# First RMSNorm: the 1/rms scaling moves into the TensorE transpose and the adaLN shift into the ScalarE copy

A Trainium2 kernel in raw Bass, reviewed for correctness before it was run.

## The reference

~~~python
import jax, jax.numpy as jnp
from jax import lax
import numpy as np
D_MODEL = 2048
BATCH = 1
SEQ = 256
DEPTH = 1
ATT_HEADS = 16
ATT_KV_HEADS = 2
ATT_HEAD_DIM = 64
ATT_WIDTH = ATT_HEADS * ATT_HEAD_DIM
ATT_KV_WIDTH = ATT_KV_HEADS * ATT_HEAD_DIM
WINDOW = 128
ATT_BLOCK = 128
ROPE_DIM = ATT_HEAD_DIM // 4
ROPE_THETA = 500000.0
M_HEADS = 4
M_QK_DIM = 128
M_V_DIM = 256
M_QK_WIDTH = M_HEADS * M_QK_DIM
M_WIDTH = M_HEADS * M_V_DIM
M_CHUNK = 64
CONV_WIDTH = 4
D_FF = 5632
NORM_EPS = 1e-6
NEG_INF = -1e30
N_MOD = 9
PROJ_SIZES = (ATT_WIDTH, ATT_KV_WIDTH, ATT_KV_WIDTH,
              2 * M_QK_WIDTH, M_WIDTH,
              M_HEADS, M_HEADS, M_WIDTH,
              2 * D_MODEL)
PROJ_OUT = sum(PROJ_SIZES)
kernel_name = "hybrid_swa_mlstm_macaron_adaln"
def _split_cols(t, sizes):
    idx = np.cumsum(sizes)[:-1].tolist()
    return jnp.split(t, idx, axis=-1)
def _rmsnorm(x, g):
    x32 = x.astype(jnp.float32)
    y = x32 * lax.rsqrt(jnp.mean(x32 * x32, axis=-1, keepdims=True) + NORM_EPS)
    return y.astype(x.dtype) * g
def _modulate(x, shift, scale):
    return x * (1 + scale) + shift
def _swiglu(x, w_in, w_out):
    a, b = jnp.split(x @ w_in, 2, axis=-1)
    return (jax.nn.silu(a) * b) @ w_out
def _partial_rope(x, positions):
    half = ROPE_DIM // 2
    inv_freq = jnp.power(ROPE_THETA, -jnp.arange(half, dtype=jnp.float32) * 2.0 / ROPE_DIM)
    ang = positions.astype(jnp.float32)[..., None] * inv_freq
    cos, sin = jnp.cos(ang)[:, :, None, :], jnp.sin(ang)[:, :, None, :]
    xr = x[..., :ROPE_DIM].astype(jnp.float32)
    x1, x2 = xr[..., :half], xr[..., half:]
    rot = jnp.concatenate([x1 * cos - x2 * sin, x2 * cos + x1 * sin], axis=-1)
    return jnp.concatenate([rot.astype(x.dtype), x[..., ROPE_DIM:]], axis=-1)
def _sliding_window_attention(q, k, v, sinks):
    B, T, Hq, hd = q.shape
    nb = T // ATT_BLOCK
    G = Hq // ATT_KV_HEADS
    qb = q.reshape(B, nb, ATT_BLOCK, ATT_KV_HEADS, G, hd)
    def band(t):
        tp = jnp.pad(t, ((0, 0), (ATT_BLOCK, 0), (0, 0), (0, 0)))
        prev = tp[:, :T].reshape(B, nb, ATT_BLOCK, ATT_KV_HEADS, hd)
        cur = t.reshape(B, nb, ATT_BLOCK, ATT_KV_HEADS, hd)
        return jnp.concatenate([prev, cur], axis=2)
    kb, vb = band(k), band(v)
    s = jnp.einsum('bnqhgd,bnkhd->bnhgqk', qb, kb,
                   preferred_element_type=jnp.float32) * (hd ** -0.5)
    qi = jnp.arange(ATT_BLOCK)[:, None] + ATT_BLOCK
    kj = jnp.arange(2 * ATT_BLOCK)[None, :]
    band_ok = (kj <= qi) & (kj > qi - WINDOW)
    blk_ok = (jnp.arange(nb)[:, None, None] > 0) | (kj[None] >= ATT_BLOCK)
    mask = band_ok[None] & blk_ok
    s = jnp.where(mask[None, :, None, None], s, NEG_INF)
    sink = sinks.astype(jnp.float32).reshape(1, 1, ATT_KV_HEADS, G, 1, 1)
    m = jnp.maximum(jnp.max(s, axis=-1, keepdims=True), sink)
    p = jnp.exp(s - m)
    denom = jnp.sum(p, axis=-1, keepdims=True) + jnp.exp(sink - m)
    o = jnp.einsum('bnhgqk,bnkhd->bnqhgd', (p / denom).astype(v.dtype), vb)
    return o.reshape(B, T, Hq * hd)
def _causal_conv(x, w, b):
    C = x.shape[-1]
    y = lax.conv_general_dilated(x, w[:, None, :].astype(x.dtype), window_strides=(1,),
                                 padding=((CONV_WIDTH - 1, 0),),
                                 dimension_numbers=('NWC', 'WIO', 'NWC'),
                                 feature_group_count=C)
    return y + b
def _mlstm_chunkwise(q, k, v, i_pre, f_pre):
    B, T, H, dk = q.shape
    dv = v.shape[-1]
    L = M_CHUNK
    nc = T // L
    f32 = jnp.float32
    def chunks(t):
        return jnp.moveaxis(t.astype(f32).reshape(B, nc, L, H, -1), 3, 1)
    qc = chunks(q)
    kc = chunks(k) * (dk ** -0.5)
    vc = chunks(v)
    ig = jnp.moveaxis(i_pre.astype(f32).reshape(B, nc, L, H), 3, 1)
    logf = jax.nn.log_sigmoid(jnp.moveaxis(f_pre.astype(f32).reshape(B, nc, L, H), 3, 1))
    bcum = jnp.cumsum(logf, axis=-1)
    b_last = bcum[..., -1]
    g = b_last[..., None] - bcum + ig
    g_max = jnp.max(g, axis=-1)
    w = jnp.exp(g - g_max[..., None])
    C_loc = jnp.einsum('bhcl,bhcld,bhcle->bhcde', w, kc, vc)
    n_loc = jnp.einsum('bhcl,bhcld->bhcd', w, kc)
    def step(carry, inp):
        C, n, m = carry
        Cl, nl, gm, bl = inp
        m_new = jnp.maximum(bl + m, gm)
        a = jnp.exp(bl + m - m_new)
        s = jnp.exp(gm - m_new)
        C_new = a[..., None, None] * C + s[..., None, None] * Cl
        n_new = a[..., None] * n + s[..., None] * nl
        return (C_new, n_new, m_new), (C, n, m)
    init = (jnp.zeros((B, H, dk, dv), f32), jnp.zeros((B, H, dk), f32),
            jnp.full((B, H), NEG_INF, f32))
    xs = (jnp.moveaxis(C_loc, 2, 0), jnp.moveaxis(n_loc, 2, 0),
          jnp.moveaxis(g_max, 2, 0), jnp.moveaxis(b_last, 2, 0))
    _, (C_in, n_in, m_in) = lax.scan(step, init, xs)
    C_in = jnp.moveaxis(C_in, 0, 2)
    n_in = jnp.moveaxis(n_in, 0, 2)
    m_in = jnp.moveaxis(m_in, 0, 2)
    a_log = bcum + m_in[..., None]
    D = bcum[..., :, None] - bcum[..., None, :] + ig[..., None, :]
    causal = jnp.tril(jnp.ones((L, L), dtype=bool))
    D = jnp.where(causal, D, NEG_INF)
    m_t = jnp.maximum(a_log, jnp.max(D, axis=-1))
    inter = jnp.exp(a_log - m_t)
    qk = jnp.einsum('bhctd,bhcsd->bhcts', qc, kc) * jnp.exp(D - m_t[..., None])
    num = (inter[..., None] * jnp.einsum('bhctd,bhcde->bhcte', qc, C_in)
           + jnp.einsum('bhcts,bhcse->bhcte', qk, vc))
    den = inter * jnp.einsum('bhctd,bhcd->bhct', qc, n_in) + jnp.sum(qk, axis=-1)
    h = num / jnp.maximum(jnp.abs(den), jnp.exp(-m_t))[..., None]
    return jnp.moveaxis(h, 1, 3).reshape(B, T, H * dv).astype(v.dtype)
def _head_rmsnorm(h, g):
    B, T, _ = h.shape
    return _rmsnorm(h.reshape(B, T, M_HEADS, M_V_DIM), 1).reshape(B, T, M_WIDTH) * g
def _hybrid_mixer(u, positions, w_in, conv_w, conv_b, b_igate, b_fgate, sinks,
                  mlstm_norm_g, w_att_up, w_mlstm_up, w_out):
    B, T, _ = u.shape
    proj = u @ w_in
    aq, ak, av, mqk, mv, mi, mf, mo, gates = _split_cols(proj, PROJ_SIZES)
    q = _partial_rope(aq.reshape(B, T, ATT_HEADS, ATT_HEAD_DIM), positions)
    k = _partial_rope(ak.reshape(B, T, ATT_KV_HEADS, ATT_HEAD_DIM), positions)
    v = av.reshape(B, T, ATT_KV_HEADS, ATT_HEAD_DIM)
    y_att = _sliding_window_attention(q, k, v, sinks) @ w_att_up
    mqk = jax.nn.silu(_causal_conv(mqk, conv_w, conv_b))
    mq, mk = jnp.split(mqk, 2, axis=-1)
    hm = _mlstm_chunkwise(mq.reshape(B, T, M_HEADS, M_QK_DIM),
                          mk.reshape(B, T, M_HEADS, M_QK_DIM),
                          mv.reshape(B, T, M_HEADS, M_V_DIM),
                          mi + b_igate, mf + b_fgate)
    hm = _head_rmsnorm(hm, mlstm_norm_g) * jax.nn.sigmoid(mo)
    y_m = hm @ w_mlstm_up
    g_att, g_m = jnp.split(jax.nn.sigmoid(gates), 2, axis=-1)
    return (g_att * y_att + g_m * y_m) @ w_out
def setup_inputs(seed: int = 0) -> dict:
    key = jax.random.key(seed)
    ks = jax.random.split(key, 24)
    f32 = jnp.float32
    D = D_MODEL
    def nrm(k, shape, scale):
        return jax.random.normal(k, shape, f32) * scale
    x = nrm(ks[0], (BATCH, SEQ, D), 1.0)
    c = nrm(ks[1], (BATCH, D), 1.0)
    offset = jax.random.randint(ks[2], (BATCH, 1), 0, 4096, dtype=jnp.int32)
    positions = (offset + jnp.arange(SEQ, dtype=jnp.int32)[None, :]).astype(jnp.int32)
    return {
        'x': x,
        'c': c,
        'positions': positions,
        'w_ada': nrm(ks[3], (DEPTH, D, N_MOD * D), 0.5 * D ** -0.5),
        'b_ada': nrm(ks[4], (DEPTH, N_MOD * D), 0.02),
        'norm1_g': 1.0 + nrm(ks[5], (DEPTH, D), 0.02),
        'ffn1_w_in': nrm(ks[6], (DEPTH, D, 2 * D_FF), D ** -0.5),
        'ffn1_w_out': nrm(ks[7], (DEPTH, D_FF, D), D_FF ** -0.5),
        'norm2_g': 1.0 + nrm(ks[8], (DEPTH, D), 0.02),
        'w_in': nrm(ks[9], (DEPTH, D, PROJ_OUT), D ** -0.5),
        'conv_w': nrm(ks[10], (DEPTH, CONV_WIDTH, 2 * M_QK_WIDTH), CONV_WIDTH ** -0.5),
        'conv_b': nrm(ks[11], (DEPTH, 2 * M_QK_WIDTH), 0.02),
        'b_igate': nrm(ks[12], (DEPTH, M_HEADS), 0.1),
        'b_fgate': jnp.linspace(3.0, 6.0, M_HEADS, dtype=f32)[None, :] + nrm(ks[13], (DEPTH, M_HEADS), 0.1),
        'sinks': nrm(ks[14], (DEPTH, ATT_HEADS), 1.0),
        'mlstm_norm_g': 1.0 + nrm(ks[15], (DEPTH, M_WIDTH), 0.02),
        'w_att_up': nrm(ks[16], (DEPTH, ATT_WIDTH, D), ATT_WIDTH ** -0.5),
        'w_mlstm_up': nrm(ks[17], (DEPTH, M_WIDTH, D), M_WIDTH ** -0.5),
        'w_out': nrm(ks[18], (DEPTH, D, D), D ** -0.5),
        'norm3_g': 1.0 + nrm(ks[19], (DEPTH, D), 0.02),
        'ffn2_w_in': nrm(ks[20], (DEPTH, D, 2 * D_FF), D ** -0.5),
        'ffn2_w_out': nrm(ks[21], (DEPTH, D_FF, D), D_FF ** -0.5),
        'final_g': 1.0 + nrm(ks[22], (D,), 0.02),
    }
def reference(x, c, positions, w_ada, b_ada, norm1_g, ffn1_w_in, ffn1_w_out, norm2_g,
              w_in, conv_w, conv_b, b_igate, b_fgate, sinks, mlstm_norm_g, w_att_up,
              w_mlstm_up, w_out, norm3_g, ffn2_w_in, ffn2_w_out, final_g):
    h = x
    cond = jax.nn.silu(c)
    for l in range(DEPTH):
        mod = cond @ w_ada[l] + b_ada[l]
        sh1, sc1, gt1, sh2, sc2, gt2, sh3, sc3, gt3 = [m[:, None, :] for m in jnp.split(mod, N_MOD, axis=-1)]
        u = _modulate(_rmsnorm(h, norm1_g[l]), sh1, sc1)
        h = h + 0.5 * gt1 * _swiglu(u, ffn1_w_in[l], ffn1_w_out[l])
        u = _modulate(_rmsnorm(h, norm2_g[l]), sh2, sc2)
        h = h + gt2 * _hybrid_mixer(u, positions, w_in[l], conv_w[l], conv_b[l], b_igate[l],
                                    b_fgate[l], sinks[l], mlstm_norm_g[l], w_att_up[l],
                                    w_mlstm_up[l], w_out[l])
        u = _modulate(_rmsnorm(h, norm3_g[l]), sh3, sc3)
        h = h + 0.5 * gt3 * _swiglu(u, ffn2_w_in[l], ffn2_w_out[l])
    return _rmsnorm(h, final_g)
_drawn_inputs = setup_inputs
def setup_inputs(seed=0):
    import zlib
    import numpy as np
    out = dict(_drawn_inputs(seed))
    spreads = {}
    factors = {'b_ada': 3.692,
     'norm1_g': 8.0,
     'norm2_g': 8.0,
     'conv_b': 200.0,
     'b_igate': 200.0,
     'sinks': 64.0,
     'mlstm_norm_g': 173.365,
     'norm3_g': 24.266,
     'final_g': 22.374,
     'conv_w': 4.383}
    for name, (base, spread) in spreads.items():
        noise = np.random.default_rng([zlib.crc32(name.encode()), seed]).standard_normal(out[name].shape)
        drawn = base * np.exp(spread * noise) if base else spread * noise
        out[name] = __import__('jax').numpy.asarray(drawn.astype(out[name].dtype))
    for name, factor in factors.items():
        out[name] = (out[name] * factor).astype(out[name].dtype)
    return out
~~~

## The kernel before

This version passed the check below.

Parts that the change does not touch are left out, as marked.

~~~python
from contextlib import ExitStack
import numpy as np
import concourse.bass as bass
from concourse import mybir
F32 = mybir.dt.float32
F32R = mybir.dt.float32r
I32 = mybir.dt.int32
ALU = mybir.AluOpType
ACT = mybir.ActivationFunctionType
AX = mybir.AxisListType
P = 128
NC = 512
RING = 4
ADA_RING = 4
ADA_W = 1024
EPS = 1e-6
NEG = -1e30
ROPE_THETA = 500000.0
WINDOW = 128
TWO_PI_A = 6.28125
TWO_PI_B = float(np.float32(np.floor((2 * np.pi - 6.28125) * 2 ** 20) / 2 ** 20))
TWO_PI_C = float(2 * np.pi - 6.28125 - TWO_PI_B)
ROUND_MAGIC = 12582912.0
# ... lines 24 to 26 left out
def build(nc, x, c, positions, w_ada, b_ada, norm1_g, ffn1_w_in, ffn1_w_out, norm2_g, w_in,
          conv_w, conv_b, b_igate, b_fgate, sinks, mlstm_norm_g, w_att_up, w_mlstm_up, w_out,
          norm3_g, ffn2_w_in, ffn2_w_out, final_g, out):
    T, D = x.shape[1], x.shape[2]
    TT = T // P
    KD = D // P
    FF = ffn1_w_out.shape[1]
    HQ = sinks.shape[1]
    ATT = w_att_up.shape[1]
    HD = ATT // HQ
    MH = b_igate.shape[1]
    MW = w_mlstm_up.shape[1]
    MV = MW // MH
    MQK2 = conv_w.shape[2]
    DK = MQK2 // (2 * MH)
    CONV = conv_w.shape[1]
    KVW = (w_in.shape[2] - ATT - MQK2 - 2 * MW - 2 * MH - 2 * D) // 2
    KV = KVW // HD
    OK = ATT
    OV = OK + KVW
    OM = OV + KVW
    OMV = OM + MQK2
    OI = OMV + MW
    OF = OI + MH
    OO = OF + MH
    OG = OO + MW
    ROT = HD // 4
    HALF = ROT // 2
    assert TT == 2 and KD == 16 and DK == P and WINDOW == P and MV == 2 * P and KV == 2
    PARTS = (4, 4, 3)
# ... lines 57 to 74 left out
    REST_W = OG - 8 * NC
    ADA = {"start0": ("pair", 0), "start1": ("pair", 2), "ffn1_in0": ("pair", 4), "ffn1_out0": ("one", 6),
# ... lines 77 to 99 left out
    GROUPS_AT = {3: (0, 1, 2), 4: (3,), 5: (4,), 6: (5,), 7: (6, 7)}
    FIRST_AT = {0: (0, 1), 1: (2,), 2: (3,), 8: (4, 5), 9: (6,), 10: (7,)}
    FIRST_TILES = {5: range(4), 6: (4, 5), 7: (6, 7)}
    START1_TILES = {0: range(2), 1: range(2, 5), 2: range(5, 8), 3: range(8, 10), 4: range(10, 13),
                    5: range(13, 16), 6: range(16, 19), 7: range(19, 32)}
    OUT_AT = {1: (0, 1), 3: (2,), 4: (3,), 5: (4,), 6: (5,), 7: (6, 7)}
    FIRST_CHUNKS = (0, 1, 4, 5, 2, 3, 6, 7)
    ROW = (0, 2, 1, 3, *range(4, 18))
    SH1, SC1, GT1, SH2, SC2, GT2, SH3, SC3, GT3 = range(9)
    with ExitStack() as ctx:
        def sb(name, shape, dt=F32):
            return ctx.enter_context(nc.sbuf_tensor(name, shape, dt))
        def psum(name, shape):
            return ctx.enter_context(nc.psum_tensor(name, shape, F32))
        def sem(name):
            return ctx.enter_context(nc.semaphore(name))
        h = sb("h", [P, TT, D])
        with nc.sbuf_tensor("raw", [P, RING, 4, NC], F32) as raw:
# ... lines 118 to 122 left out
        def shared(*groups):
            out = []
            for g in groups:
                with ExitStack() as inner:
                    out.append([inner.enter_context(nc.sbuf_tensor(*t)) for t in g])
# ... lines 128 to 162 left out
        with ExitStack() as inner:
            hid_hi = inner.enter_context(nc.sbuf_tensor("hid_hi", [P, KD, T], F32R))
            hid_lo = inner.enter_context(nc.sbuf_tensor("hid_lo", [P, KD, T], F32R))
            pad = inner.enter_context(nc.sbuf_tensor("pad", [P, 1024], F32))
            gt_row = inner.enter_context(nc.sbuf_tensor("gt_row", [P, D], F32))
            fin_row = inner.enter_context(nc.sbuf_tensor("fin_row", [P, D], F32))
# ... lines 169 to 257 left out
        PAR = {}
# ... lines 259 to 268 left out
        NPAR = sum(r[1] for r in par_rows)
        assert NPAR <= P
        bada_rows = b_ada.rearrange("a (k p) -> (a k) p", p=P)
        NB = 9 * KD
# ... lines 273 to 290 left out
        def _(sp):
            for src, n, row in par_rows:
                sp.dma_start(par_in[row:row + n, :], src).then_inc(params_in, 16)
            sp.dma_start(bada_in[:, 0, :], bada_rows[0:P, :]).then_inc(params_in, 16)
            sp.dma_start(bada_in[0:NB - P, 1, :], bada_rows[P:NB, :]).then_inc(params_in, 16)
            def load_ada(name, i, j):
# ... lines 297 to 302 left out
                sp.dma_start(ada_w[:, j % ADA_RING, :],
                             wada[:, bass.ds(kt, 1), ROW[half_row] * ADA_W:(ROW[half_row] + 1) * ADA_W])\
                    .then_inc(ada_in[j % ADA_RING], 16)
            def load(ph, i, j, src, kn, w=NC):
                cidx = ph.c0 + ph.per * i + j
                if not (isinstance(cidx, int) and cidx < RING):
                    sp.wait_ge(unit_used, 2 * (cidx - (RING - 1)))
                sp.dma_start(raw[:, j % RING, 0:kn, 0:w], src).then_inc(raw_in[j % RING], 16)
            def ffn_chunk(name, i, g, pos, j):
                src = w_ffn_in[int(name[3])][:, (j % 4) * 4:(j % 4) * 4 + 4, bass.ds(g * NC + (j // 4) * FF, NC)]
                load(plan[name], i, pos, src, 4)
            sp.dma_start(pos_i[:, :], positions.rearrange("a (t p) -> (a p) t", p=P),
                         allow_slow_non_contiguous=True).then_inc(rows_in, 16)
            sp.dma_start(sink_row[:, :], sinks.broadcast_to([P, HQ])).then_inc(rows_in, 16)
            sp.dma_start(gb_row[:, 0, :], b_igate.broadcast_to([P, MH])).then_inc(rows_in, 16)
            sp.dma_start(gb_row[:, 1, :], b_fgate.broadcast_to([P, MH])).then_inc(rows_in, 16)
            sp.dma_start(h[:, :, :], x_tok).then_inc(x_in, 16)
            over(sp, 4, lambda i, first: [load_ada("start0", i, j) for j in range(8)])
            for pos in range(4):
                ffn_chunk("ffn1_in0", 0, 0, pos, FIRST_CHUNKS[pos])
            over(sp, 4, lambda i, first: [load_ada("start1", i, j) for j in range(8)])
            def load_ffn(f):
                g0 = 0
                for p, ng in enumerate(PARTS):
                    name = f"ffn{f}_in{p}"
                    def ffn_in(i, first, name=name, g0=g0):
                        for j in range(8):
                            if first and name == "ffn1_in0":
# ... lines 331 to 339 left out
                    name = f"ffn{f}_out{p}"
                    def ffn_out(b, first, name=name, g0=g0, ng=ng):
                        for j in range(4):
                            src = w_ffn_out[f][:, g0 * 4 + j * ng:g0 * 4 + (j + 1) * ng, bass.ds(b * NC, NC)]
# ... lines 344 to 412 left out
        def _(pe):
            def unit(ph, i, j, half, k0, n, a_hi, a_lo, bank, start, stop, w=NC):
                u = 2 * (ph.c0 + ph.per * i + j) + half
                pe.wait_ge(lo_done, u + 1)
                for kk in range(n):
                    w_hi = hi[:, (2 * j + half) % 4, kk, 0:w]
                    w_lo = lo[:, j % RING, 2 * half + kk, 0:w]
                    for tt in range(TT):
# ... lines 421 to 424 left out
                        mm = pe.matmul(ps, a_lo[:, k0 + kk, tok], w_hi, start=False,
                                       stop=stop and kk == n - 1)
                mm.then_inc(unit_used, 1)
            def transposes(nb):
                pe.wait_ge(nat_ok, nb + 1)
                for b in (0, 1):
                    for ft in (0, 1):
                        for tt in range(TT):
                            mm = pe.transpose(px[:, b, ft * T + tt * P:ft * T + (tt + 1) * P],
                                              buf_b[:, tt, (2 * b + ft) * P:(2 * b + ft + 1) * P], ident[:, :])
                    mm.then_inc(nat_tr, 1)
            def flush(half_row):
                e = flush_no(half_row)
# ... lines 438 to 441 left out
                if first > 2 * GT1 + 1:
                    pe.wait_ge(gt_ok, 8 if first > 14 else 4)
                for s in range(8 * halves):
                    mm = pe.matmul(pm[:, s:s + 1], ada_acc[:, (first + s // 8) % 2, (s % 8) * P:(s % 8 + 1) * P],
                                   ones[:, 0:1], start=True, stop=True)
                mm.then_inc(flushed, 1)
            def gate_rows(n):
                pe.wait_ge(gt_diag, n + 1)
                for q in range(4):
                    if q >= 2:
                        pe.wait_ge(gt_ok, 4 * n + q - 1)
                    pe.matmul((pr, pm)[q % 2][:, :], ones[:, :], gt_row[:, q * NC:(q + 1) * NC],
                              start=True, stop=True).then_inc(gt_mm, 1)
            def in_body(ph, i, first, nat, turn_group=None, g0=0, step=None):
                if turn_group:
                    turn_group(0)
# ... lines 458 to 460 left out
                for n_, (j, half, k0, n) in enumerate(units(8, 4)):
                    if n_ == 8:
                        if nat and not first:
                            transposes(ph.nat0 + i - 1)
                        if not nat:
                            pe.wait_ge(pb_free, ph.b0 + i)
                        elif first and ph.b0 > 0:
                            pe.wait_ge(pb_free, ph.b0)
                    if step:
                        step(n_)
                    if turn_group and n_ < 8:
                        pe.wait_ge(xt_lo, g0 + n_ + 1)
                    unit(ph, i, j, half, k0 % KD, n, act_hi, act_lo, pa if n_ < 8 else pb, n_ % 8 == 0, n_ % 8 == 7)
                    if turn_group and n_ < 6:
                        turn_group(n_ + 2)
            def out_phase(ph, kn, nat_last, gate=None):
                for b in range(4):
                    bank, free, use0 = (pa, pa_free, ph.a0) if b % 2 == 0 else (pb, pb_free, ph.b0)
                    if b == 1 and gate is not None:
                        gate_rows(gate)
                    pe.wait_ge(free, use0 + b // 2)
                    for j, half, k0, n in units(4, kn):
                        if b == 0 and k0 < 4 * (kn - 1) < k0 + n + 1 or (b == 0 and k0 == 4 * (kn - 1)):
                            pe.wait_ge(nat_lo, 2 * (nat_last + 1))
                        unit(ph, b, j, half, k0, n, hid_hi, hid_lo, bank, (j, half) == (0, 0),
                             k0 + n == 4 * kn)
                        if b == 0 and (j, half) == (1, 1):
                            transposes(nat_last)
            def turn(g, count, src):
                if count >= 2:
                    pe.wait_ge(xt_f, count - 1)
                for k in (0, 1):
                    for tt in range(TT):
                        dst = px[:, g % 2, k * T + tt * P:k * T + (tt + 1) * P]
                        mm = pe.transpose(dst, src(tt, 2 * g + k), ident[:, :])
                mm.then_inc(xt_mm, 1)
            def norm_group(n, g):
                if g == 0:
                    if n == 0:
                        pe.wait_ge(x_in, 16)
                    else:
                        pe.wait_ge(h_ok, (0, 9, 13)[n])
                if g == 2:
                    pe.wait_ge(h_ok, (0, 12, 16)[n])
                turn(g, (0, 8, 24)[n] + g, lambda tt, k: h[:, tt, k * P:(k + 1) * P])
                if g == 1:
                    pe.wait_ge(diag_ok, n + 1)
                    if n > 0:
                        pe.wait_ge(gt_ok, 4 * n)
                    pe.matmul(pr[:, 0:T], ones[:, :], dg[:, :, :].rearrange("p a b -> p (a b)"),
                              start=True, stop=True).then_inc(rms_row, 1)
            def first_body(ph):
                norm_group(0, 0)
                norm_group(0, 1)
                for n_ in range(16):
                    j, half = FIRST_CHUNKS[n_ // 2], n_ % 2
                    g = 2 * (j % 4) + half
                    if n_ == 8:
                        flush(2)
                        pe.wait_ge(gain_ok, 1)
                        norm_group(0, 4)
                        norm_group(0, 5)
                    pe.wait_ge(xt_lo, g + 1)
                    unit(ph, 0, n_ // 2, half, 2 * g, 2, act_hi, act_lo, pa if j < 4 else pb, g == 0, g == 7)
                    if n_ in (0, 1, 8, 9):
                        norm_group(0, (2, 3, 6, 7)[n_ % 8 + 2 * (n_ // 8)])
            def ffn(f):
                for p, ng in enumerate(PARTS):
                    name = f"ffn{f}_in{p}"
                    ph = plan[name]
                    n = 0 if f == 1 else 2
                    if name == "ffn1_in1":
                        flush(6)
                    if name == "ffn1_in2":
                        flush(9)
                    if name == "ffn2_in0":
                        flush(15)
                    def body(i, first):
                        if first and name == "ffn1_in0":
                            first_body(ph)
                            return
                        in_body(ph, i, first, True, turn_group=(lambda g: norm_group(n, g)) if first and p == 0 else None,
                                g0=(0, 8, 24)[n])
                    over(pe, ng, body)
                    name = f"ffn{f}_out{p}"
                    done = {"ffn1_out0": 4, "ffn1_out1": 7, "ffn1_out2": 10, "ffn2_out0": 16}.get(name)
                    if done is not None:
                        flush(done)
                    out_phase(plan[name], ng, ph.nat0 + ng - 1, gate={"ffn1_out0": 0, "ffn2_out0": 2}.get(name))
            pe.wait_ge(consts, 2)
            pe.wait_ge(params_in, 16 * (len(par_rows) + 2))
            pe.transpose(px[:, 0, 0:NPAR], par_in[0:NPAR, :], ident[0:NPAR, 0:NPAR])
            pe.transpose(px[:, 0, P:2 * P], bada_in[:, 0, :], ident[:, :])
            pe.transpose(px[:, 0, 2 * P:P + NB], bada_in[0:NB - P, 1, :], ident[0:NB - P, 0:NB - P])\
# ... lines 555 to 561 left out
            def proj_step(n_):
                if n_ == 6:
                    pe.wait_ge(rope_ok, 1)
                    for g in range(KV):
                        for tt in range(TT):
                            mm = pe.transpose(pr[0:HD, g * T + tt * P:g * T + (tt + 1) * P],
                                              proj[:, tt, OK + g * HD:OK + (g + 1) * HD], ident[:, :])
                    mm.then_inc(kt_mm, 1)
                if n_ in (5, 7, 9, 11):
                    hd = (n_ - 5) // 2
# ... lines 572 to 575 left out
                    for qk in (0, 1):
                        for tt in range(TT):
                            cs = OM + qk * (MQK2 // 2) + hd * DK
                            mm = pe.transpose(px[:, hd % 2, qk * T + tt * P:qk * T + (tt + 1) * P],
                                              proj[:, tt, cs:cs + DK], ident[:, :])
                    mm.then_inc(m_tr, 1)
            over(pe, 3, lambda i, first: in_body(ph, i, first, False, g0=8,
                                                 turn_group=(lambda g: norm_group(1, g)) if first else None))
# ... lines 584 to 587 left out
            for n_, (j, half, k0, n) in enumerate(units(4, 4)):
# ... lines 589 to 595 left out
                if n_ == 7:
                    pe.wait_ge(g_diag, 1)
                    pe.wait_ge(kt_ok, 1)
                    for tt in range(TT):
                        mm = pe.matmul((pr, pm)[tt][:, :], ones[:, :], dgm[:, tt, :, :].rearrange("p a b -> p (a b)"),
                                       start=True, stop=True)
                    mm.then_inc(g_row, 1)
            def q_turn(n):
                pe.wait_ge(q_in, n + 1)
                for tt in range(TT):
                    mm = pe.transpose(px[:, 0, tt * P:(tt + 1) * P], q_st[:, tt, :], ident[:, :])
                mm.then_inc(q_mm, 1)
            def scores(n):
                pe.wait_ge(q_ok, n + 1)
                if not (isinstance(n, int) and n == 0):
                    pe.wait_ge(o_ok, n)
                for hh in (0, 1):
                    pe.matmul(pm[:, hh * P:(hh + 1) * P], q_t[:, hh, 0:P], k_g[:, 0:P], start=True, stop=True)
                    mm = pe.matmul(pr[:, hh * T:(hh + 1) * T], q_t[:, hh, P:T], k_g[:, :], start=True, stop=True)
                mm.then_inc(sc_mm, 1)
            def p_turn(n):
                pe.wait_ge(p_ok, n + 1)
                for hh in (0, 1):
                    for b in range(3):
                        mm = pe.transpose(px[:, hh, b * P:(b + 1) * P], s_sb[:, hh, b * P:(b + 1) * P], ident[:, :])
                mm.then_inc(pt_mm, 1)
            def values(n, g):
                pe.wait_ge(pt_ok, n + 1)
                for hh in (0, 1):
# ... lines 625 to 628 left out
                    mm = pe.matmul(dst, p_t[:, hh, 2, :], v1, start=False, stop=True)
                mm.then_inc(o_mm, 1)
            def heads_step(i, n_):
                g = i // 2
# ... lines 633 to 643 left out
                if n_ == 4:
                    pe.wait_ge(m_a, i + 1)
                    pe.wait_ge(mx_ok, 2 * i + 1)
                    for b in range(3):
                        mm = pe.transpose(pr[:, b * P:(b + 1) * P], w_sb[:, b * P:(b + 1) * P], ident[:, :])
                    mm.then_inc(m_at, 1)
                if n_ == 5:
                    p_turn(2 * i)
# ... lines 652 to 654 left out
                if n_ == 8:
# ... lines 656 to 658 left out
                    pe.matmul(pr[:, MV:2 * MV], a_t[:, 1, :], v0, start=True, stop=False)
                    pe.matmul(pr[:, MV:2 * MV], a_t[:, 2, :], v1, start=False, stop=True).then_inc(m_num, 1)
                if n_ == 10:
                    pe.wait_ge(m_h, i + 1)
# ... lines 663 to 697 left out
        def _(act):
# ... lines 699 to 731 left out
            def squares(h_blocks, b):
                act.wait_ge(h_ok, h_blocks)
                for tt in range(TT):
                    ins = act.activation(buf_b[:, tt, :], h[:, tt, b * NC:(b + 1) * NC], ACT.Square,
                                         accum_out=ss4[:, tt, b:b + 1])
                ins.then_inc(ss_ok, 1)
            def out_phase(ph, kn, nat_last, gate=None, scale=1.0, sq=None):
                for b in range(4):
                    for n_, (j, half, k0, n) in enumerate(units(4, kn)):
# ... lines 741 to 743 left out
                        if b == 1 and n_ == 3 and gate is not None:
                            for q in range(4):
                                act.wait_ge(gt_mm, 4 * gate + q + 1)
                                act.activation(gt_row[:, q * NC:(q + 1) * NC], (pr, pm)[q % 2][:, :],
                                               ACT.Copy, scale=scale).then_inc(gt_ok, 1)
                        if b > 0 and n_ == 5 and sq is not None:
                            squares(sq + b, b - 1)
            def turn_affine(g, count, scale, bias):
                act.wait_ge(xt_mm, count + 1)
                if count >= 2:
                    act.wait_ge(xt_lo, count - 1)
                if scale is None:
                    act.copy(buf_a[:, g % 2, :], px[:, g % 2, :]).then_inc(xt_f, 1)
                    return
                for k in (0, 1):
                    kt = 2 * g + k
                    ins = act.activation(buf_a[:, g % 2, k * T:(k + 1) * T], px[:, g % 2, k * T:(k + 1) * T],
                                         ACT.Identity, scale=scale(kt), bias=bias(kt))
                ins.then_inc(xt_f, 1)
            def root_table():
                act.activation(st[:, 2, :], ones[:, 0:TT], ACT.Sqrt)
            def root(n):
                act.wait_ge(rt_ok, 2 * n + 1)
                act.activation(st[:, 2, :], st[:, 1, :], ACT.Sqrt).then_inc(rt_ok, 1)
            def norm(n, h_blocks, sh, g0, n_):
                if n_ == (3 if n > 0 else 0):
                    if n > 0:
                        root_table()
                        squares(h_blocks, 3)
                        root(n)
                    act.wait_ge(diag_ok, n + 1)
                for g in (FIRST_AT if n == 0 else GROUPS_AT).get(n_, ()):
                    if (n, g) == (0, 4):
                        act.wait_ge(gain_ok, 1)
                    turn_affine(g, g0 + g, lambda k: gain[:, k:k + 1], lambda k: 0.0)
            def silu(k):
                def run(i):
                    first = isinstance(i, int) and k.nat0 + i == 0
                    act.wait_ge(unit_used, 2 * (k.c0 + k.per * i) + (12 if first else 8))
                    if not (isinstance(i, int) and k.nat0 + i == 0):
                        act.wait_ge(nat_ok, k.nat0 + i)
                    act.activation(buf_a[:, :, :], pa[:, :, :], ACT.Silu).then_inc(pa_free, 1)
                return run
            def ffn(f, mid):
                for p, ng in enumerate(PARTS):
                    ph = plan[f"ffn{f}_in{p}"]
                    over(act, ng, lambda i, first: in_body(ph, i, first, silu(ph), None, True,
                                                           mid=mid if p == 0 else None))
                    name = f"ffn{f}_out{p}"
                    out_phase(plan[name], ng, ph.nat0 + ng - 1,
                              gate={"ffn1_out0": 0, "ffn2_out0": 2}.get(name), scale=0.5,
                              sq=(8 if f == 1 else 24) if p == 2 else None)
            act.wait_ge(par_ok, 1)
            act.activation(cond[:, :], par[:, PAR["c"]:PAR["c"] + KD], ACT.Silu).then_inc(cond_ok, 1)
            act.wait_ge(rope_ang, 1)
            act.activation(ang[:, 6:8, :, :], ang[:, 4:6, :, :], ACT.Sin).then_inc(trig_ok, 1)
            act.wait_ge(x_in, 16)
            act.wait_ge(bada_ok, 1)
            for b in range(3):
                for tt in range(TT):
                    ins = act.activation(buf_b[:, tt, :], h[:, tt, b * NC:(b + 1) * NC], ACT.Square,
                                         accum_out=ss4[:, tt, b:b + 1])
# ... lines 806 to 809 left out
            root(0)
            ffn(1, lambda n_: norm(0, None, SH1, 0, n_))
            def evac(ph, bank, free, after, dst, func, c0):
                def run(i):
                    act.wait_ge(consts, 2)
                    act.wait_ge(unit_used, 2 * (ph.c0 + ph.per * i) + after)
                    act.activation(dst[:, :, bass.ds(i * (2 * NC) + c0, NC)], bank[:, :, :], func)\
                        .then_inc(free, 1)
                return run
            ph = plan["proj"]
            copy_a = evac(ph, pa, pa_free, 8, proj, ACT.Copy, 0)
# ... lines 821 to 958 left out
        def _(dve):
# ... lines 960 to 971 left out
            def ada(name, i, j):
                what = ada_tile(name, i, j)
                kind = ADA[name][0]
                if what is None:
                    if j == 0:
                        dve.wait_ge(flushed, flush_no(ADA[name][1] - 2) + 1)
                        dve.memset(ada_acc[:, ADA[name][1] % 2, :], 0.0).then_inc(ada_zero, 1)
                    return
                tile, half_row, kt = what
                dve.wait_ge(ada_in[j % ADA_RING], 16 * ada_use(name, i, j))
                wt = ada_w[:, j % ADA_RING, :]
                acc = ada_acc[:, half_row % 2, :]
                if isinstance(kt, int) and kt == 0:
                    if half_row > 1:
                        dve.wait_ge(flushed, flush_no(half_row - 2) + 1)
                    dve.tensor_scalar(acc, wt, cond[:, 0:1], None, ALU.mult).then_inc(ada_done, 1)
                    return
                dve.wait_ge(ada_done, tile - 1 if kind == "pair" else tile)
                if kind == "late":
                    dve.wait_ge(ada_zero, 1)
                dve.scalar_tensor_tensor(out=acc, in0=wt, scalar=cond[:, bass.ds(kt, 1)], in1=acc,
                                         op0=ALU.mult, op1=ALU.add).then_inc(ada_done, 1)
            def ada_use(name, i, j):
                tiles = 4 if ADA[name][0] == "one" else 8
                it = i - 1 if ADA[name][0] == "late" else i
                return ada_first[name] // ADA_RING + (tiles // ADA_RING) * it + j // ADA_RING + 1
            def norm_split(groups, n, sh, count0):
                for g in groups:
                    dve.wait_ge(xt_f, count0 + g + 1)
                    dve.wait_ge(rms_row, n + 1)
                    t = buf_a[:, g % 2, :].rearrange("p (k t) -> p k t", k=2)
                    link(dve.tensor_tensor(t, t, pr[:, 0:T].unsqueeze(1).broadcast_to([P, 2, T]), ALU.mult))
                    shift = [mod[:, sh * KD + 2 * g + k:sh * KD + 2 * g + k + 1] for k in (0, 1)]
                    for k in (0, 1):
                        ins = dve.tensor_scalar(act_hi[:, 2 * g + k, :], t[:, k, :], shift[k], None, ALU.add)
                    ins.then_inc(xt_hi, 1)
                    dve.wait_ge(xt_hi, count0 + g + 1)
                    for k in (0, 1):
                        ins = dve.scalar_tensor_tensor(out=act_lo[:, 2 * g + k, :], in0=t[:, k, :], scalar=shift[k],
                                                       in1=act_hi[:, 2 * g + k, :].bitcast(F32),
                                                       op0=ALU.add, op1=ALU.subtract)
                    ins.then_inc(xt_lo, 1)
            def mod_row(half_row):
                e = flush_no(half_row)
                first, halves = flush_at[e]
                dve.wait_ge(flushed, e + 1)
                for k in range(halves):
                    row = ROW[first + k]
                    cols = slice(8 * row, 8 * (row + 1))
                    ins = dve.tensor_tensor(mod[:, cols], pm[:, 8 * k:8 * (k + 1)], bada[:, cols], ALU.add)
                ins.then_inc(mod_ok, 1)
            def nat_evac(nb, slot):
                for b in (0, 1):
                    dve.wait_ge(nat_hi, 2 * nb + b + 1)
                    k = 4 * slot + 2 * b
                    dve.tensor_tensor(hid_lo[:, bass.ds(k, 2), :], px[:, b, :].rearrange("p (k t) -> p k t", k=2),
                                      hid_hi[:, bass.ds(k, 2), :].bitcast(F32), ALU.subtract).then_inc(nat_lo, 1)
# ... lines 1029 to 1051 left out
            def add_out(ph, b, gate):
                bank, free = (pa, pa_free) if b % 2 == 0 else (pb, pb_free)
                dve.wait_ge(unit_used, 2 * (ph.c0 + ph.per * (b + 1)))
                if b == 0:
                    dve.wait_ge(gt_ok, 4 * gate + 4)
                row = gt_row[:, b * NC:(b + 1) * NC].unsqueeze(1).broadcast_to([P, TT, NC])
                dve.tensor_tensor(buf_a[:, :, :], bank[:, :, :], row, ALU.mult).then_inc(free, 1)
                use = (ph.a0 if b % 2 == 0 else ph.b0) + b // 2 + 1
                dve.wait_ge(free, use)
                hs = h[:, :, b * NC:(b + 1) * NC]
                dve.tensor_tensor(hs, hs, buf_a[:, :, :], ALU.add).then_inc(h_ok, 1)
            def out_phase(name, kn, nat_last, hid_tail, gate, flush_m=(), diag_m=None):
                ph = plan[name]
# ... lines 1065 to 1092 left out
            def newton(r, v, t0, t1, res):
# ... lines 1094 to 1096 left out
                link(dve.tensor_tensor(res, r, t1, ALU.mult))
            def turn_split(groups, count0):
                for g in groups:
                    dve.wait_ge(xt_f, count0 + g + 1)
                    src = buf_a[:, g % 2, :].rearrange("p (k t) -> p k t", k=2)
                    ks = slice(2 * g, 2 * g + 2)
                    dve.tensor_copy(act_hi[:, ks, :], src).then_inc(xt_hi, 1)
                    dve.wait_ge(xt_hi, count0 + g + 1)
                    dve.tensor_tensor(act_lo[:, ks, :], src, act_hi[:, ks, :].bitcast(F32), ALU.subtract)\
# ... lines 1106 to 1110 left out
            def gains(sc, g, k0, k1, ready):
# ... lines 1112 to 1115 left out
                dve.scalar_tensor_tensor(out=gain[:, k0:k1], in0=mod[:, sc * KD + k0:sc * KD + k1], scalar=1.0,
                                         in1=par[:, PAR[g] + k0:PAR[g] + k1], op0=ALU.add, op1=ALU.mult)\
                    .then_inc(ready, 1)
            def norm(n, sh, sc, g, g0, n_):
                if n_ == 3:
                    diagonals(n)
# ... lines 1122 to 1124 left out
            def ffn(f, mid):
                for p, ng in enumerate(PARTS):
# ... lines 1127 to 1136 left out
                    mid = at_3(tail, nxt)
                return tail
            def at_3(tail, half_row):
                def run(n_):
                    if n_ == 3:
                        tail()
                        if half_row is not None:
                            mod_row(half_row)
                return run
            def angles():
                dve.wait_ge(rows_in, 64)
# ... lines 1148 to 1152 left out
                link(dve.tensor_scalar(ang[:, 3, :, :], base, 1.0 / (2 * np.pi), 0.25, ALU.mult, ALU.add))
                link(dve.tensor_scalar(ang[:, 2:4, :, :], ang[:, 2:4, :, :], ROUND_MAGIC, None, ALU.add))
                link(dve.tensor_scalar(ang[:, 2:4, :, :], ang[:, 2:4, :, :], ROUND_MAGIC, None, ALU.subtract))
                for part in (TWO_PI_A, TWO_PI_B, TWO_PI_C):
                    src = (base, base) if part == TWO_PI_A else (ang[:, 4, :, :], ang[:, 5, :, :])
                    dve.scalar_tensor_tensor(out=ang[:, 4, :, :], in0=ang[:, 2, :, :], scalar=-part, in1=src[0],
                                             op0=ALU.mult, op1=ALU.add)
                    link(dve.scalar_tensor_tensor(out=ang[:, 5, :, :], in0=ang[:, 3, :, :], scalar=-part, in1=src[1],
                                                  op0=ALU.mult, op1=ALU.add))
                link(dve.tensor_scalar(ang[:, 5, :, :], ang[:, 5, :, :], float(np.pi / 2), None, ALU.add))
                dve.tensor_scalar(ang[:, 4:6, :, :], ang[:, 4:6, :, :], 3.1415925, -3.1415925, ALU.min, ALU.max)\
                    .then_inc(rope_ang, 1)
            for i in range(HALF):
                dve.memset(inv_f[:, i:i + 1], float(np.float32(ROPE_THETA ** (-i * 2.0 / ROT))))
            dve.wait_ge(par_tr, 1)
            dve.tensor_copy(par[:, 0:NPAR], px[:, 0, 0:NPAR]).then_inc(par_ok, 1)
            dve.tensor_copy(bada[:, :], px[:, 0, P:P + NB]).then_inc(bada_ok, 1)
            dve.wait_ge(par_ok, 1)
            dve.wait_ge(bada_ok, 1)
            dve.wait_ge(cond_ok, 1)
            angles()
            diagonals(0)
            over(dve, 4, lambda i, first: [ada("start0", i, j) for j in range(8)])
            def first_norm(n_):
                if n_ == 0:
                    mod_row(0)
                    gains(SC1, "g1", 0, KD // 2, diag_ok)
                norm_split(FIRST_AT.get(n_, ()) if n_ < 8 else (), 0, SH1, 0)
                for tile in START1_TILES.get(n_, ()):
                    ada("start1", tile // 8, tile % 8)
                if n_ == 7:
                    mod_row(2)
                    gains(SC1, "g1", KD // 2, KD, gain_ok)
                norm_split(FIRST_AT.get(n_, ()) if n_ >= 8 else (), 0, SH1, 0)
            tail = ffn(1, first_norm)
            def mid2(n_):
                if n_ == 3:
                    tail()
                    mod_row(11)
                norm(1, SH2, SC2, "g2", 8, n_)
            ph = plan["proj"]
            def rope():
                dve.wait_ge(trig_ok, 1)
                dve.wait_ge(pa_free, ph.a0 + 3)
                dve.wait_ge(pb_free, ph.b0 + 2)
                HR = HQ + KV
                for tt in range(TT):
                    qk = proj[:, tt, 0:OV].rearrange("p (h d) -> p h d", d=HD)
                    x1, x2 = qk[:, :, 0:HALF], qk[:, :, HALF:ROT]
                    sin = ang[:, 6, tt, :].unsqueeze(1).broadcast_to([P, HR, HALF])
                    cos = ang[:, 7, tt, :].unsqueeze(1).broadcast_to([P, HR, HALF])
                    r = [rope_t[:, k, :].rearrange("p (h d) -> p h d", d=HALF) for k in range(4)]
                    dve.tensor_tensor(r[0], x1, cos, ALU.mult)
                    dve.tensor_tensor(r[1], x2, sin, ALU.mult)
                    dve.tensor_tensor(r[2], x2, cos, ALU.mult)
                    link(dve.tensor_tensor(r[3], x1, sin, ALU.mult))
                    dve.tensor_tensor(x1, r[0], r[1], ALU.subtract)
                    link(dve.tensor_tensor(x2, r[2], r[3], ALU.add))
                dve.memset(xpad[:, :, 0:CONV - 1], 0.0).then_inc(rope_ok, 1)
            def conv(hd):
                dve.wait_ge(m_pad, hd + 1)
                dve.wait_ge(rope_ok, 1)
                for s in range(CONV):
                    for qk in (0, 1):
                        cw = PAR["conv_w"] + s * (MQK2 // P) + qk * MH + hd
                        src = xpad[:, qk, s:s + T].rearrange("p (t c) -> p t c", t=TT)
                        dst = m_cols(hd, qk)
                        if s == 0:
                            ins = dve.tensor_scalar(dst, src, par[:, cw:cw + 1], None, ALU.mult)
                        else:
                            ins = dve.scalar_tensor_tensor(out=dst, in0=src, scalar=par[:, cw:cw + 1],
                                                           in1=dst, op0=ALU.mult, op1=ALU.add)
                    if s < CONV - 1:
                        link(ins)
# ... lines 1227 to 1272 left out
            def chain(i, ins):
                count[0] += 1
                ins.then_inc(dve_step, 1)
                dve.wait_ge(dve_step, heads_base + i * HEAD_LINKS + count[0])
            def soft_a(i, n):
                dve.wait_ge(sc_mm, n + 1)
# ... lines 1279 to 1353 left out
            HEAD_LINKS = 17
# ... lines 1355 to 1431 left out
_INS = ['x', 'c', 'positions', 'w_ada', 'b_ada', 'norm1_g', 'ffn1_w_in', 'ffn1_w_out', 'norm2_g', 'w_in',
        'conv_w', 'conv_b', 'b_igate', 'b_fgate', 'sinks', 'mlstm_norm_g', 'w_att_up', 'w_mlstm_up',
        'w_out', 'norm3_g', 'ffn2_w_in', 'ffn2_w_out', 'final_g']
def kernel(**inputs):
# ... lines 1436 to 1441 left out
    for name in _INS:
        a = _np.ascontiguousarray(inputs[name])
        arrays[f"in_{name}_dram"] = a
        args.append(nc.dram_tensor(f"in_{name}_dram", a.shape, _mybir.dt.from_np(a.dtype), kind="ExternalInput").ap())
    shape = inputs["x"].shape
    args.append(nc.dram_tensor("out_0_dram", shape, _mybir.dt.float32, kind="ExternalOutput").ap())
# ... lines 1448 to 1451 left out
~~~

## The change

For the first norm, each 128×128 block of `h` is multiplied on TensorE by the diagonal matrix `dg[:, tt, :]`, so one matmul both turns the block and scales every token by its 1/rms. ScalarE then applies gain and shift in one affine copy out of `px`. VectorE only splits the result into high and low parts with the existing `turn_split`. The second and third norms keep the old route through the broadcast row in `pr`, with the `rms_row` count lowered by one.

~~~diff
--- before.py
+++ after.py
@@ -485,29 +485,35 @@
                         unit(ph, b, j, half, k0, n, hid_hi, hid_lo, bank, (j, half) == (0, 0),
                              k0 + n == 4 * kn)
                         if b == 0 and (j, half) == (1, 1):
                             transposes(nat_last)
-            def turn(g, count, src):
+            def turn(g, count, src, scaled=False):
                 if count >= 2:
                     pe.wait_ge(xt_f, count - 1)
                 for k in (0, 1):
                     for tt in range(TT):
                         dst = px[:, g % 2, k * T + tt * P:k * T + (tt + 1) * P]
-                        mm = pe.transpose(dst, src(tt, 2 * g + k), ident[:, :])
+                        if scaled:
+                            mm = pe.matmul(dst, src(tt, 2 * g + k), dg[:, tt, :], start=True, stop=True)
+                        else:
+                            mm = pe.transpose(dst, src(tt, 2 * g + k), ident[:, :])
                 mm.then_inc(xt_mm, 1)
             def norm_group(n, g):
+                def src(tt, k):
+                    return h[:, tt, k * P:(k + 1) * P]
+                if n == 0:
+                    if g == 0:
+                        pe.wait_ge(diag_ok, 1)
+                    turn(g, g, src, scaled=True)
+                    return
                 if g == 0:
-                    if n == 0:
-                        pe.wait_ge(x_in, 16)
-                    else:
-                        pe.wait_ge(h_ok, (0, 9, 13)[n])
+                    pe.wait_ge(h_ok, (0, 9, 13)[n])
                 if g == 2:
                     pe.wait_ge(h_ok, (0, 12, 16)[n])
-                turn(g, (0, 8, 24)[n] + g, lambda tt, k: h[:, tt, k * P:(k + 1) * P])
+                turn(g, (0, 8, 24)[n] + g, src)
                 if g == 1:
                     pe.wait_ge(diag_ok, n + 1)
-                    if n > 0:
-                        pe.wait_ge(gt_ok, 4 * n)
+                    pe.wait_ge(gt_ok, 4 * n)
                     pe.matmul(pr[:, 0:T], ones[:, :], dg[:, :, :].rearrange("p a b -> p (a b)"),
                               start=True, stop=True).then_inc(rms_row, 1)
             def first_body(ph):
                 norm_group(0, 0)
@@ -774,9 +780,10 @@
                     act.wait_ge(diag_ok, n + 1)
                 for g in (FIRST_AT if n == 0 else GROUPS_AT).get(n_, ()):
                     if (n, g) == (0, 4):
                         act.wait_ge(gain_ok, 1)
-                    turn_affine(g, g0 + g, lambda k: gain[:, k:k + 1], lambda k: 0.0)
+                    turn_affine(g, g0 + g, lambda k: gain[:, k:k + 1],
+                                lambda k: mod[:, sh * KD + k:sh * KD + k + 1] if n == 0 else 0.0)
             def silu(k):
                 def run(i):
                     first = isinstance(i, int) and k.nat0 + i == 0
                     act.wait_ge(unit_used, 2 * (k.c0 + k.per * i) + (12 if first else 8))
@@ -997,9 +1004,9 @@
                 return ada_first[name] // ADA_RING + (tiles // ADA_RING) * it + j // ADA_RING + 1
             def norm_split(groups, n, sh, count0):
                 for g in groups:
                     dve.wait_ge(xt_f, count0 + g + 1)
-                    dve.wait_ge(rms_row, n + 1)
+                    dve.wait_ge(rms_row, n)
                     t = buf_a[:, g % 2, :].rearrange("p (k t) -> p k t", k=2)
                     link(dve.tensor_tensor(t, t, pr[:, 0:T].unsqueeze(1).broadcast_to([P, 2, T]), ALU.mult))
                     shift = [mod[:, sh * KD + 2 * g + k:sh * KD + 2 * g + k + 1] for k in (0, 1)]
                     for k in (0, 1):
@@ -1176,15 +1183,15 @@
             def first_norm(n_):
                 if n_ == 0:
                     mod_row(0)
                     gains(SC1, "g1", 0, KD // 2, diag_ok)
-                norm_split(FIRST_AT.get(n_, ()) if n_ < 8 else (), 0, SH1, 0)
+                turn_split(FIRST_AT.get(n_, ()) if n_ < 8 else (), 0)
                 for tile in START1_TILES.get(n_, ()):
                     ada("start1", tile // 8, tile % 8)
                 if n_ == 7:
                     mod_row(2)
                     gains(SC1, "g1", KD // 2, KD, gain_ok)
-                norm_split(FIRST_AT.get(n_, ()) if n_ >= 8 else (), 0, SH1, 0)
+                turn_split(FIRST_AT.get(n_, ()) if n_ >= 8 else (), 0)
             tail = ffn(1, first_norm)
             def mid2(n_):
                 if n_ == 3:
                     tail()
~~~

## The check

The check is the build for the chip, then a run in the instruction-level simulator with its race detector on. The run must end, and the outputs must be finite and agree with the reference within bounds. The ways it can end:

A. it passes
B. a data race: two accesses to the same memory (SBUF, PSUM or DRAM) that nothing orders, a PSUM bank conflict among them
C. a semaphore race: a wait that different increments can meet, or an increment or clear that is not ordered with a wait and can change what the wait sees
D. deadlock or hang: instructions wait on each other for ever, whether the build finds the cycle, the simulator stops, or the run times out
E. NaN or inf turns up in an output or on the way
F. wrong values: finite, but they differ from the reference by more than the check allows
G. a read of memory that was never written or still holds another tile's data, or an access out of bounds
H. the build refuses the kernel: no space, an operand or instruction that the hardware rules do not allow, or a check of the builder such as low-precision accumulation
I. the chip stops the program with an error

## The review, before the run

**Matmul and layout.** A matmul gives `lhsT.T @ rhs` (the Trainium skill, "TensorE: Matmul & The Clock Gate"). With `h[:, tt, k*P:(k+1)*P]` stationary and `dg[:, tt, :]` moving, output `[f, t]` is `h[t, f] * r[t]`. The old row came from `ones` times `dg` flattened as `(a b)`, so `dg[:, tt, :]` is the diagonal for token tile `tt`. The destination columns `k*T + tt*P` agree. `h` is F32 by default, and `ones` is used against F32 `ada_acc` and `gt_row`, so `dg` should be F32 too.

**PSUM.** Four matmuls with `start=True, stop=True` fill disjoint columns of one `px` bank. Nothing accumulates, so clearing the written-bits does no harm (the skill's "PSUM — Partial Sum Buffer"). Bank reuse is still held by `pe.wait_ge(xt_f, count - 1)`. The parameter transposes in `px` were copied out by VectorE before it reached `diag_ok`.

**Dropped `x_in` wait on PE.** PE now waits `diag_ok >= 1`. ScalarE waits `x_in` before the squares, `root(0)` passes through `rt_ok`, VectorE runs `diagonals(0)`, and `gains(..., diag_ok)` follows. The load of `h` is therefore ordered transitively.

**Deadlock.** `diag_ok` 1 needs `mod_row(0)`, which needs `flushed` from PE. Before the change, `norm_group(0, 1)` waited on `diag_ok` ahead of the first unit. The needed flush therefore already preceded `first_body`. The wait moves earlier by one or two turns, and nothing VectorE does before `diag_ok` needs those turns. Groups 4 to 7 still follow `flush(2)` and `gain_ok`.

**Shift on ScalarE.** `ROW = (0, 2, 1, 3, ...)`, so `mod_row(0)` writes columns 0–7 and 16–23: SH1 and SC1, first half. `mod_row(2)` writes 8–15 and 24–31. Groups 0–3 read shift columns 0–7 after `diag_ok`; groups 4–7 read 8–15 after `gain_ok`. Both `gains` calls follow the matching `mod_row` on VectorE. The later `mod` write touches other columns. A `[P,1]` bias is a legal operand.

**Counts.**
- `turn_split` raises `xt_hi` and `xt_lo` once per group with `count0 = 0`, as `norm_split` did. All eight groups give 8, so norm 1 still starts at 8.
- `rms_row` now reaches 1 in norm 1 and 2 in norm 2, and `dve.wait_ge(rms_row, n)` asks for exactly that.
- Eight `link` steps disappear. The count before the heads loop enters as `heads_base`, whose definition is not shown. It is harmless if it follows the link counter.

**Longer life of `dg`.** It is now read until group 7. VectorE overwrites it in `diagonals(1)`, after `turn_split` has waited `xt_f >= 8`, which follows `xt_mm >= 8`. All 32 reads are done by then. The same chain orders later writes to `h`.

**`buf_a` and `pr`.** ScalarE rewrites a half of `buf_a` only after `xt_lo >= count - 1`. The first SiLU waits 12 units, past the last `xt_lo`. `pr` has no norm-0 user left; `gate_rows(0)` becomes its first writer, and norms 1 and 2 keep `gt_ok, 4 * n`.

**Numerics.** `gain*(h*r) + shift` equals the old `(gain*h)*r + shift` up to fp32 rounding. The off-diagonal terms are zeros times finite values. F32 matmul already carries the scores.

**Least trust.** The body of `diagonals` is not shown. If it guarded `dg` with a wait on `rms_row >= n`, norm 1 would now wait for a row that only its own diagonals can release. The old `norm_split(0)` already made VectorE wait for that matmul, so such a guard was unnecessary. An alias of `dg` with a buffer written during the first FFN phase would be the other hidden danger.

Chances: A 87%, B 3%, C 1%, D 4%, E 0.5%, F 3%, G 0.5%, H 1%, I 0%.

Forecast: A

## The result

The version passed the check.

## Which parts matter

Each of these was run through the same check:

- the change without its part at lines 495 to 509 (from `mm = pe.transpose(dst, src(tt, 2 * g + k), ident[:, :])`) of the kernel before: failed with a data race ("PsumBankConflict: PSUM bank conflict (core 0): DVE READ(pr) and the earlier PE WRITE(pr) both use PSUM bank 7, partitions 0-31, and nothing orders them: the earlier instruction is PE instruction #3401 and engine DVE is only synchronized with PE instructions through #3396. Two engines may not access one 2048-byte PSUM bank within the same 32-partition quadrant at the same time, reads included and whether or not their bytes overlap (here partitions 0-127 on PE and 0-127 on DVE): the bank is one single-ported RAM per partition and the hardware does not arbi")
- the change without its part at lines 1001 to 1001 (from `dve.wait_ge(rms_row, n + 1)`) of the kernel before: deadlocked ("DeadlockException: Deadlock detected! / simulate(): machine quiescent with 10 timeline(s) still parked — deadlock: /   core 0 I-11350: parked on SemWait { wait: SyncWait { sync_type: semaphore, id: 137, ant_name: Some("xt_mm"), wait_mode: sem_ge_imm, wait_value: Some(11), wait_reg: None }, receive_overhead_ns: 4 }")

## Why

The first norm no longer uses the broadcast row. Its scale now comes from `mm = pe.matmul(dst, src(tt, 2 * g + k), dg[:, tt, :], start=True, stop=True)`, which gives `h[t, f] * r[t]` already turned. Each of the four matmuls of a group writes its own columns of `px` once, so clearing the written-bits loses nothing.

**The `rms_row` count.** Only norms 1 and 2 now issue the `pr` matmul, so the semaphore reads 1, then 2. `dve.wait_ge(rms_row, n)` asks for exactly those values. The two runs with a part left out break this in opposite directions.

- With the new PE part left out, norm 0 again raises `rms_row`. The wait for 1 in norm 1 is then met by the old increment. The run stopped with a conflict between "DVE READ(pr) and the earlier PE WRITE(pr)", DVE being synchronized with PE "only" through an earlier instruction. This fits norm 1: `xt_f` for its group 0 covers PE up to that group's transposes, while the `pr` matmul comes after group 1's. The report does not name the norm.
- With the old `rms_row, n + 1` kept, norm 1 wants 2 and only 1 arrives. In PE's order, `pe.wait_ge(xt_lo, g0 + n_ + 1)` and the unit come before `turn_group(n_ + 2)`. In VectorE's order, the `rms_row` wait comes before the instruction that raises `xt_lo`. VectorE thus holds `xt_lo` below 9, PE waits for 9 before it turns group 2, and ScalarE waits in `turn_affine` for that turn. The printed `xt_mm` wait value of 11 is count 10, which is group 2 of norm 1 (`g0 = 8`). The other parked timelines are not printed, so the VectorE and PE positions are read from the code.

**Readiness of `dg` and `h`.** `pe.wait_ge(diag_ok, 1)` now stands before the first turn and replaces PE's wait on `x_in`. VectorE raises `diag_ok` in `gains`, after `diagonals(0)`, whose body is not printed but which needs the result of ScalarE's squares, made after `act.wait_ge(x_in, 16)`. The wait orders PE after the write of `dg`. `diagonals(0)` also stands ahead of the `start0` tiles in VectorE's order, and the waits inside `flush` are not printed, so whether PE would be ordered without the new wait is open (not run). The earlier place adds no cycle: the old wait stood after turn 1, and VectorE needs neither turn 0 nor turn 1 before `diag_ok`.

**Longer use of `dg`.** It is read by 32 matmuls, up to group 7. Before `diagonals(1)`, VectorE has passed `dve.wait_ge(xt_f, count0 + g + 1)` up to 8, and ScalarE raises each `xt_f` only after the matching `xt_mm`. Those reads are finished.

**The shift.** ScalarE reads `mod` columns 0–7 after `diag_ok` and 8–15 after `gain_ok`. `ROW` puts columns 0–7 in `mod_row(0)` and 8–15 in `mod_row(2)`, and each precedes the matching `gains`. PE also waits for `gain_ok` before it turns group 4, so ScalarE's `xt_mm` wait carries the same order a second time.

**The split.** `turn_split` raises `xt_hi` and, by a line that is not printed, `xt_lo` once per group, as `norm_split` did, so norm 1 still starts from 8. Keeping `norm_split` here would have multiplied by a `pr` row that norm 0 no longer produces (not run).

**Not settled.** No run isolates the bias change, the `turn_split` change or the new `diag_ok` wait alone. The body of `diagonals`, the type of `dg` and the source of `heads_base` are not printed. The pass shows only that they do no visible harm.

## On a chip

The simulator pass leaves open whether a chip's fp32 matmul by a diagonal keeps the same accuracy as the former transpose followed by a VectorE multiply; nothing shown states that accuracy. The ordering rests on semaphores in the code. No timing is shown, so any gain in speed is also open.

## The review in hindsight

The forecast of a pass was right. The step that decided it is the count "`rms_row` now reaches 1 in norm 1 and 2 in norm 2, and `dve.wait_ge(rms_row, n)` asks for exactly that." Both runs with a part left out fail on this pairing, one by a conflict on `pr` and one by a deadlock.

The concern over a hidden `rms_row` guard inside `diagonals` was a fair place for the least trust. The review also gave the reason against it: the old `norm_split(0)` already made VectorE wait for that matmul. The pass rules out a guard that norm 1 could not meet.

Two small flaws remain. "The wait moves earlier by one or two turns" is loose: the old wait stood after turn 1, so it moves by exactly two. "F32 matmul already carries the scores" was not checked, since the types of `q_t` and `k_g` are not printed; `gate_rows`, with `gt_row` declared F32, would have been the better witness.

## What to carry to other kernels

When one phase stops raising a counting semaphore, lower every later wait on it by the same amount, and change producer and consumer together. A wait left too high can deadlock, while a wait left too low can be met by an old increment and become a data race; both happened in the runs above. In a deadlock report, turn the printed wait value back into a count to find the phase that stands still.
